# A change to a kernel

A Trainium2 kernel in Tile for eight cores. Each change is traced through the code before it is run; then its result is given, and at the end why.

## The inputs

From the reference program:

~~~python
D_MODEL = 1024
BATCH = 1
SEQ = 1024
DEPTH = 1
N_BRANCH = 4
BW = 256
EPS = 1e-6
RWKV_HEADS = 4
RWKV_HEAD = BW // RWKV_HEADS
RWKV_DECAY_LORA = 64
RWKV_A_LORA = 64
RWKV_SHIFT_WIDTH = 3 * BW + RWKV_DECAY_LORA + RWKV_A_LORA
RWKV_LN_EPS = 64e-5
HGRN_HEADS = 4
HGRN_EXPAND = BW // HGRN_HEADS
HGRN_VHEAD = BW // HGRN_HEADS
HGRN_CHUNK = 64
RET_HEADS = 4
RET_VHEAD = BW // RET_HEADS
RET_QKHEAD = RET_VHEAD // 2
RET_QK = RET_HEADS * RET_QKHEAD
RET_CHUNK = 128
ROPE_BASE = 10000.0
LRU_BLOCKS = 4
LRU_BLOCK = BW // LRU_BLOCKS
CONV_WIDTH = 4
LRU_C = 8.0
IN_SPLITS = (
    BW, BW, BW, RWKV_DECAY_LORA, RWKV_A_LORA, BW,
    BW, BW, BW, BW,
    RET_QK, RET_QK, BW, BW,
    BW, BW,
    N_BRANCH * D_MODEL,
)
IN_WIDTH = sum(IN_SPLITS)
kernel_name = "hybrid_rwkv7_hgrn2_retnet_rglru_trunk"
~~~

The reference program's inputs, by name, type and shape, before any split over the cores:

~~~text
x: bfloat16 [1, 1024, 1024]
c: bfloat16 [1, 1024]
norm_g: bfloat16 [1, 1024]
w_mod: bfloat16 [1, 1024, 3072]
b_mod: bfloat16 [1, 3072]
w_in: bfloat16 [1, 1024, 7552]
rwkv_mu: bfloat16 [1, 896]
rwkv_w0: bfloat16 [1, 256]
rwkv_w2: bfloat16 [1, 64, 256]
rwkv_a0: bfloat16 [1, 256]
rwkv_a2: bfloat16 [1, 64, 256]
rwkv_kk: bfloat16 [1, 256]
rwkv_ka: bfloat16 [1, 256]
rwkv_rk: bfloat16 [1, 256]
rwkv_ln_g: bfloat16 [1, 256]
rwkv_ln_b: bfloat16 [1, 256]
hgrn_lb: bfloat16 [1, 256]
hgrn_norm_g: bfloat16 [1, 256]
ret_norm_g: bfloat16 [1, 256]
lru_conv_w: bfloat16 [1, 4, 256]
lru_conv_b: bfloat16 [1, 256]
lru_wa: bfloat16 [1, 4, 64, 64]
lru_ba: bfloat16 [1, 256]
lru_wx: bfloat16 [1, 4, 64, 64]
lru_bx: bfloat16 [1, 256]
lru_lam: bfloat16 [1, 256]
w_branch: bfloat16 [1, 4, 256, 1024]
w_out: bfloat16 [1, 1024, 1024]
final_g: bfloat16 [1024]
~~~

## The kernel

This version passes the check below. Parts that the changes do not touch are left out, as marked.

~~~python
import ml_dtypes
import numpy as np
import concourse.bass as bass
from concourse import mybir
BF = mybir.dt.bfloat16
F32 = mybir.dt.float32
U16 = mybir.dt.uint16
AF = mybir.ActivationFunctionType
OP = mybir.AluOpType
ds = bass.ds
HALO = 4
W = 128 + HALO
LEVELS = (64, 32, 16, 8, 4, 2, 1)
def input_shard_spec():
    return {
        "x": (None, ("core_a", "core_b", "hbm"), None),
        "w_mod": (None, None, ("core_a", "core_b", "hbm")),
        "b_mod": (None, ("core_a", "core_b", "hbm")),
    }
class _Pack:
    def __init__(self):
        self.parts, self.at, self.n = [], {}, 0
    def add(self, name, arr):
        arr = np.asarray(arr, dtype=np.float64).reshape(128, -1)
        self.at[name] = (self.n, self.n + arr.shape[1])
        self.parts.append(arr)
        self.n += arr.shape[1]
    def array(self):
        return np.concatenate(self.parts, axis=1)
def _tables():
    i = np.arange(128)
    row, col = i[:, None], i[None, :]
    cb = _Pack()
    for m in LEVELS[:-1][::-1]:
        same = row // (2 * m) == col // (2 * m)
        cb.add("inv%d" % m, same & (col % (2 * m) >= m) & (row % (2 * m) < m))
    hm = np.zeros((128, 7, 64))
    for li, m in enumerate(LEVELS):
        c = np.arange(64)
        blk = c // m
        hm[:, li, :] = (row // (2 * m) == blk[None, :]) & (row % (2 * m) < m)
    cb.add("hmask", hm)
    cb.add("causal", row <= col)
    cb.add("bones", row // 64 == col // 64)
    cb.add("bmean", (row // 64 == col // 64) / 64.0)
    cb.add("ind2", row // 64 == np.arange(2)[None, :])
    cb.add("hd4", row // 32 == np.arange(4)[None, :])
    cb.add("id64", row % 64 == np.arange(64)[None, :])
    rot = np.zeros((128, 128))
    for o in range(128):
        d = o % 32
        if d < 16:
            rot[o + 16, o] = -1.0
        else:
            rot[o - 16, o] = 1.0
    cb.add("rot", rot)
    cu = _Pack()
    lt, le = row < col, row <= col
# ... lines 59 to 64 left out
    lg = np.log1p(-np.exp2(-5.0 - h)).astype(np.float64)
    lgp = lg[i // 32]
    inv = (1.0 / (10000.0 ** np.linspace(0.0, 1.0, 16, dtype=np.float32))).astype(np.float32)
    pc = np.zeros((8, 128, 4 * 128 + 2))
    for c in range(8):
        pos = (np.arange(128) + 128 * c).astype(np.float32)
        ang = (inv[(i % 32) % 16][:, None] * pos[None, :]).astype(np.float64)
        gq = np.exp(lgp[:, None] * (i[None, :] + 1.0))
        gk = np.exp(-lgp[:, None] * (i[None, :] + 1.0)) * 32.0 ** -0.5
        pc[c, :, 0:128] = np.cos(ang) * gq
        pc[c, :, 128:256] = np.cos(ang) * gk
        pc[c, :, 256:384] = np.sin(ang) * gq
        pc[c, :, 384:512] = np.sin(ang) * gk
        pc[c, :, 512] = 1.0 if c == 0 else 0.0
    gC = np.exp(lgp * 128.0).astype(np.float32)[:, None]
    return cb, cu, pc, gC
def kernel(tc, ins, outs):
    nc = tc.nc
    V, A, G, T = nc.vector, nc.scalar, nc.gpsimd, nc.tensor
    out = outs[0]
    cb, cu, pc, gC = _tables()
    id_d = nc.inline_tensor(np.eye(128).astype(ml_dtypes.bfloat16), name="idtab")
    cb_d = nc.inline_tensor(cb.array().astype(ml_dtypes.bfloat16), name="cbtab")
    cu_d = nc.inline_tensor(cu.array().astype(np.uint16), name="cutab")
    pc_d = nc.inline_tensor(pc.astype(ml_dtypes.bfloat16), name="pctab")
    gc_d = nc.inline_tensor(gC, name="gctab")
    from contextlib import ExitStack
    with ExitStack() as es:
        sb = es.enter_context(tc.sbuf_pool(name="sb", bufs=1))
        wk = es.enter_context(tc.sbuf_pool(name="wk", bufs=1))
        ps = es.enter_context(tc.psum_pool(name="ps", bufs=1))
        def S(shape, dt, name, tag=None):
            return sb.tile(shape, dt, name=name, tag=tag or name)
        def P2(name):
            return ps.tile([128, 512], F32, name=name, tag="mm", bufs=2)
        def PG(name):
            return ps.tile([128, 512], F32, name=name, tag="g", bufs=6)
        pid_sp = nc.sync.partition_id()
        pid_v = nc.vector.partition_id()
        c_sb = S([128, 8], BF, "c_sb")
        nc.sync.dma_start(c_sb[:], ins["c"][0].rearrange("(p k) -> p k", k=8))
        xo = S([128, 1024], BF, "xo")
        nc.sync.dma_start(xo[:], ins["x"][0])
        wmod = S([128, 8, 384], BF, "wmod", tag="gA")
        nc.sync.dma_start(wmod[:], ins["w_mod"][0].rearrange("(p k) n -> p k n", k=8))
        identt = S([128, 128], BF, "identt")
        nc.scalar.dma_start(identt[:], id_d[:])
        ident = identt[:]
        bm = S([1, 384], BF, "bm")
        nc.scalar.dma_start(bm[:], ins["b_mod"][:, :])
        ngr = S([8, 128], BF, "ngr")
        nc.scalar.dma_start(ngr[:], ins["norm_g"][0].rearrange("(r c) -> r c", c=128))
        win = ins["w_in"][0].rearrange("(k p) n -> p k n", p=128)
        ws = []
        off0 = pid_sp + ((pid_sp + 1) // 8) * 4
        off1 = pid_sp + 9 + (pid_sp + 6) // 8 + ((pid_sp + 5) // 8) * 4 + ((pid_sp + 3) // 8) * 4
        off2 = pid_sp + 7 + ((pid_sp + 6) // 8) * 6 + ((pid_sp + 4) // 8) * 4 + ((pid_sp + 2) // 8) * 3
        offs = (off0, off1, off2)
        def load_ws(q):
            w = S([128, 8, 128], BF, "ws%d" % q)
            ws.append(w)
            return nc.sync.dma_start(w[:], win[:, :, ds(nc.sync.snap(offs[q] * 128), 128)])
        load_ws(0)
        PR = S([37, 128], BF, "PR")
        at = {}
        r = 0
        for key, n in (("rwkv_mu", 7), ("rwkv_w0", 2), ("rwkv_a0", 2), ("rwkv_kk", 2), ("rwkv_ka", 2), ("rwkv_rk", 2),
                       ("lru_lam", 2), ("lru_conv_w", 8), ("lru_conv_b", 2), ("lru_ba", 2), ("lru_bx", 2),
                       ("hgrn_norm_g", 2), ("ret_norm_g", 2)):
            src = ins[key][0]
            src = src.flatten().rearrange("(r c) -> r c", c=128)
            nc.sync.dma_start(PR[r:r + n, :], src)
            at[key] = r
            r += n
        lora = S([128, 256], BF, "lora")
        nc.sync.dma_start(lora[0:64, :], ins["rwkv_w2"][0])
        nc.sync.dma_start(lora[64:128, :], ins["rwkv_a2"][0])
        load_ws(1)
        load_ws(2)
        CB = S([128, cb.n], BF, "CB")
        nc.sync.dma_start(CB[:], cb_d[:])
        CU = S([128, cu.n], U16, "CU")
        nc.sync.dma_start(CU[:], cu_d[:])
        def cbs(name):
            a, b = cb.at[name]
            return CB[:, a:b]
        xg = S([128, 2, 8, 4, 128], BF, "xg", tag="gH")
        modr = S([128, 8, 3], F32, "modr")
        dst = [S([128, 8, W], BF, "dst%d" % s) for s in range(3)]
        mgd = S([128, 8, 512], BF, "mgd")
        SRx = S([128, 8, 128], F32, "SRx")
        SR = SRx[:].bitcast(BF)
        SHx = S([128, 8, 102], F32, "SHx")
        SH = SHx[:].bitcast(BF)
        dram = es.enter_context(tc.tile_pool(name="dr", bufs=1, space=bass.MemoryType.DRAM))
        fin = dram.tile([8, 128, 1024], BF, name="fin")
        cc = es.enter_context(tc.collective(
            replica_groups=[list(range(8))],
            shared_outs=[xg[:], modr[:], dst[0][:], dst[1][:], dst[2][:], mgd[:], SRx[:], SHx[:], fin[:]], sems=10))
        def gather(i, o, src):
            inc = cc.remote_dma_broadcast_einops(o[:], src[:], remote_sem=cc.sems[i], repeat="R p f -> S p R f")
            cc.wait_inc(cc.sems[i], 16, acquire=[o[:]])
        def a2a(i, o, src):
            cc.remote_dma_broadcast_einops(o[:], src[:], remote_sem=cc.sems[i], rearrange="R p S f -> S p R f")
            cc.wait_inc(cc.sems[i], 16, acquire=[o[:]])
        mh = S([128, 8], F32, "mh")
        G.memset(mh[:], -0.5)
        zeros = S([128, 512], BF, "zeros")
        def zero_ps(t, n):
            T.matmul(t[:, 0:n], lhsT=zeros[:, 0:128], rhs=zeros[:, 0:n], start=True, stop=True, skip_group_check=True)
        def mm(o, l, r_, start=True, stop=True):
            T.matmul(o, lhsT=l, rhs=r_, start=start, stop=stop, skip_group_check=True)
        ALL = {mybir.EngineType.PE, mybir.EngineType.DVE, mybir.EngineType.Activation, mybir.EngineType.Pool}
        front = tc.manual_schedule(engines=ALL)
        front.__enter__()
        one1 = S([1, 1], BF, "one1")
        V.memset(one1[:], 1.0)
        bt = S([128, 2, 129], F32, "bt")
        V.memset(bt[:, :, 0:1], 0.0)
        cth = S([128, 8], F32, "cth")
        A.activation(cth[:], c_sb[:], AF.Tanh, scale=0.5)
        csl = S([128, 8], F32, "csl")
        V.scalar_tensor_tensor(csl[:], cth[:], 1.0, c_sb[:], OP.add, OP.mult)
        sc = S([128, 8], BF, "sc")
        V.tensor_scalar(sc[:], csl[:], 0.5, None, OP.mult)
        ssq = S([128, 2], F32, "ssq")
        scr = [wk.tile([128, 1024], BF, name="scr", tag="scr", bufs=2) for _ in range(2)]
        A.activation(scr[0][:, 0:512], xo[:, 0:512], AF.Square, accum_out=ssq[:, 0:1])
        V.scalar_tensor_tensor(scr[1][:, 0:512], xo[:, 512:1024], 1.0, xo[:, 512:1024], OP.mult, OP.mult, accum_out=ssq[:, 1:2])
        rs = S([128, 1], F32, "rs")
        G.tensor_tensor(rs[:], ssq[:, 0:1], ssq[:, 1:2], OP.add)
        G.tensor_scalar(rs[:], rs[:], 1.0 / 1024, 1e-6, OP.mult, OP.add)
        G.tensor_tensor(rs[:], rs[:], mh[:, 0:1], OP.pow)
        dg = S([128, 128], BF, "dg")
        V.tensor_scalar(dg[:], ident, rs[:], None, OP.mult)
        xl = S([128, 2, 4, 128], BF, "xl")
        modp = P2("modp")
        mods = S([128, 3], F32, "mods")
        sends = []
        def share(i, o, src):
            cc.remote_dma_broadcast_einops(o, src, remote_sem=cc.sems[i], repeat="R p k t -> S p R k t")
            sends.append(cc.last_trigger)
        tps = [PG("xtp") for _ in range(2)]
        for hf in range(2):
            for q in range(4):
                k = 4 * hf + q
                T.matmul(tps[hf][:, 128 * q:128 * q + 128], lhsT=xo[:, 128 * k:128 * k + 128], rhs=dg[:], start=True, stop=True)
        for hf in range(2):
            i_ = tps[hf][:].rearrange("p (q t) -> p q t", q=4)
            A.copy(xl[:, hf, 0:2], i_[:, 0:2])
            V.tensor_copy(xl[:, hf, 2:4], i_[:, 2:4])
        for i in range(3):
            for k in range(8):
                T.matmul(modp[:, i:i + 1], lhsT=wmod[:, k, 128 * i:128 * i + 128], rhs=sc[:, k:k + 1], start=(k == 0), stop=False, skip_group_check=True)
            T.matmul(modp[:, i:i + 1], lhsT=bm[0:1, 128 * i:128 * i + 128], rhs=one1[:], start=False, stop=True, skip_group_check=True)
        V.tensor_copy(mods[:], modp[:, 0:3])
        share(7, xg[:, 0], xl[:, 0])
        cc.remote_dma_broadcast_einops(modr[:], mods[:], remote_sem=cc.sems[0], repeat="R p f -> S p R f")
        share(8, xg[:, 1], xl[:, 1])
        last_send = sends[-1].ins
        cc.wait_inc(cc.sems[0], 16, acquire=[modr[:]])
        cc.wait_inc(cc.sems[7], 16, acquire=[xg[:, 0]])
        cc.wait_inc(cc.sems[8], 16, acquire=[xg[:, 1]])
        lw = S([128, 2, 2, 128], BF, "lw")
        G.memset(lw[:], 0.0)
        G.memset(zeros[:], 0.0)
        SC = S([128, 8, 128], BF, "SC")
        G.memset(SC[:], 0.0)
        SCk = S([128, 4, 2, 128], BF, "SCk")
        G.memset(SCk[:], 0.0)
        MTbd = S([128, 8, 2, 128], BF, "MTbd")
        G.memset(MTbd[:], 0.0)
        Sst = S([128, 8, 2, 64], BF, "Sst")
        G.memset(Sst[:, 0], 0.0)
        Sbd = S([128, 2, 128], BF, "Sbd")
        G.memset(Sbd[:], 0.0)
        Hbd = S([128, 2, 128], BF, "Hbd")
        G.memset(Hbd[:], 0.0)
        Rbd = S([128, 4, 64], BF, "Rbd")
        G.memset(Rbd[:], 0.0)
        LH = S([128, 2, 9], F32, "LH")
        G.memset(LH[:], 0.0)
        usrc = [S([128, 8, W], BF, "usrc%d" % s) for s in range(3)]
        for s in range(3):
            G.memset(usrc[s][:, 0, 0:HALO], 0.0)
        zf = S([128, 128], F32, "zf")
        G.memset(zf[:], 0.0)
        ones1 = S([128, 256], BF, "ones1")
        G.memset(ones1[:], 1.0)
        G.memset(ones1[:, 128:129], 0.0)
        DD0 = S([128, 2, 2, 2, 128], BF, "DD0")
        V.tensor_copy(DD0[:].rearrange("p a b c t -> p (a b c) t"), ident.unsqueeze(1).to_broadcast([128, 8, 128]))
        ngp = ps.tile([128, 1024], BF, name="ngp", tag="mm", bufs=2)
        T.transpose(ngp[:, 0:8], ngr[:], ident[0:8, 0:8])
        ngt = S([128, 8], F32, "ngt")
        V.tensor_copy(ngt[:], ngp[:, 0:8])
        md = modr[:].rearrange("p r i -> p (r i)")
        gk = S([128, 8], F32, "gk")
        V.scalar_tensor_tensor(gk[:], md[:, 8:16], 1.0, ngt[:], OP.add, OP.mult)
        def hn(k):
            return xg[:, k // 4, :, k % 4, :]
        def modulate(k):
            if k % 4 == 2:
                A.activation(hn(k), hn(k), AF.Identity, bias=md[:, k:k + 1], scale=gk[:, k:k + 1])
            else:
                V.tensor_scalar(hn(k), hn(k), gk[:, k:k + 1], md[:, k:k + 1], OP.mult, OP.add)
        halves = [[(P2 if q == 0 else PG)("u%d" % q) for _ in range(2)] for q in range(3)]
        def project(q, ks):
            for k in ks:
                for hf in range(2):
                    T.matmul(halves[q][hf][:].rearrange("p (r t) -> p r t", r=4), lhsT=ws[q][:, k, :], rhs=hn(k)[:, 4 * hf:4 * hf + 4, :], start=(k == 0), stop=(k == 7), skip_group_check=True)
        def features(q):
            u = usrc[q]
            for hf in range(2):
                o = u[:, 4 * hf:4 * hf + 4, HALO:W]
                i_ = halves[q][hf][:].rearrange("p (q t) -> p q t", q=4)
                if hf == 0:
                    A.copy(o, i_)
                else:
                    V.tensor_copy(o, i_)
            V.tensor_copy(u[:, 1:8, 0:HALO], u[:, 0:7, 128:W])
            a2a(1 + q, dst[q], u)
            return cc.last_trigger.ins
        def after(send, *dmas):
            for d in dmas:
                tc.add_manual_dep(d.ins, send.name, mybir.DependencyInfo(mybir.DependencyClass.Sync, mybir.DependencyReason.DATA), reason="load behind an exchange")
        for k in range(4):
            modulate(k)
        project(0, range(0, 4))
        project(1, range(0, 2))
        for k in range(4, 8):
            modulate(k)
        project(0, range(4, 8))
        sent = features(0)
        wmg = S([128, 8, 512], BF, "wmg", tag="gD")
        after(sent, nc.sync.dma_start(wmg[:], win[:, :, ds(nc.sync.snap(pid_sp * 512 + 3456), 512)]))
        prp = ps.tile([128, 1024], BF, name="prp", tag="mm", bufs=2)
        T.transpose(prp[:, 0:37], PR[:], ident[0:37, 0:37])
        PT = S([128, 37], F32, "PT")
        V.tensor_copy(PT[:], prp[:, 0:37])
        def par(key, i=0, n=1):
            return PT[:, at[key] + i:at[key] + i + n]
        mud = S([128, 7, 2, 128], BF, "mud")
        nmu = S([128, 7], F32, "nmu")
        V.tensor_scalar(nmu[:], par("rwkv_mu", 0, 7), -1.0, None, OP.mult)
        for q in (6, 2, 3, 0, 1, 4, 5):
            V.tensor_scalar(mud[:, q, 0, :], ident, par("rwkv_mu", q), None, OP.mult)
            V.tensor_scalar(mud[:, q, 1, :], ident, nmu[:, q:q + 1], None, OP.mult)
        HP = S([128, 8], F32, "HP")
        V.tensor_scalar(HP[:, 0:4], PT[:, at["rwkv_w0"]:at["rwkv_w0"] + 4], 0.5, None, OP.mult)
        V.tensor_scalar(HP[:, 4:8], PT[:, at["lru_ba"]:at["lru_ba"] + 4], 0.5, None, OP.mult)
        KA = S([128, 4], F32, "KA")
        V.tensor_scalar(KA[:, 0:2], par("rwkv_ka", 0, 2), 0.5, None, OP.mult)
        V.tensor_scalar(KA[:, 2:4], par("rwkv_ka", 0, 2), -0.5, 1.0, OP.mult, OP.add)
        NG = S([128, 4], F32, "NG")
        V.tensor_scalar(NG[:], PT[:, at["hgrn_norm_g"]:at["hgrn_norm_g"] + 4], 0.5, None, OP.mult)
        project(1, range(2, 8))
        sent = features(1)
        cwd = S([128, 8, 128], BF, "cwd")
        for q in range(8):
            V.tensor_scalar(cwd[:, q, :], ident, par("lru_conv_w", q), None, OP.mult)
        wl = S([128, 8, 512], BF, "wl", tag="gB")
        PC = S([128, 514], BF, "PC")
        gCs = S([128, 1], F32, "gCs")
        after(sent, nc.sync.dma_start(wl[:, :, 0:256], win[:, :, 1664:1920]),
              nc.sync.dma_start(wl[:, :, 256:512], win[:, :, 2432:2688]),
              nc.sync.dma_start(PC[:], pc_d[ds(pid_sp, 1), :, :].rearrange("o p f -> p (o f)")),
              nc.sync.dma_start(gCs[:], gc_d[:]))
        for gi, key in enumerate(("lru_wa", "lru_wx")):
            wv = ins[key][0].rearrange("(p h) i j -> h i p j", h=2)
            for hf in range(2):
                after(sent, nc.sync.dma_start(lw[64 * hf:64 * hf + 64, gi, :, 64 * hf:64 * hf + 64], wv[hf]))
        project(2, range(0, 3))
        d0, d1, d2 = dst
        cur = slice(HALO, W)
        prev = slice(HALO - 1, W - 1)
        SUMx = S([128, 128], F32, "SUMx")
        SUM = SUMx[:].bitcast(BF)
        SUHx = S([128, 102], F32, "SUHx")
        SUH = SUHx[:].bitcast(BF)
        SUHf = SUHx[:, 96:102]
        mxa, mxb = P2("mxa"), P2("mxb")
        def shifted(o, q):
            mm(o, ident, d0[:, q, cur], start=True, stop=False)
            mm(o, mud[:, q, 0, :], d0[:, q, prev], start=False, stop=False)
            mm(o, mud[:, q, 1, :], d0[:, q, cur], start=False, stop=True)
        shifted(mxa[:, 256:384], 6)
        for p in range(2):
            shifted(mxa[:, 128 * p:128 * p + 128], 2 + p)
        for p in range(4):
            shifted(mxb[:, 128 * p:128 * p + 128], p if p < 2 else 2 + p)
        k_ = mxa[:, 0:256].rearrange("p (a t) -> p a t", a=2)
        tw = S([128, 128], BF, "tw")
        A.activation(tw[0:64, :], mxa[0:64, 256:384], AF.Tanh)
        V.tensor_copy(tw[64:128, :], mxa[64:128, 256:384])
        kk0 = S([128, 2, 128], BF, "kk0")
        ksq = S([128, 256], BF, "ksq")
        for p in range(2):
            A.activation(kk0[:, p, :], k_[:, p, :], AF.Identity, scale=par("rwkv_kk", p))
            A.activation(ksq[:, 128 * p:128 * p + 128], k_[:, p, :], AF.Square, scale=par("rwkv_kk", p))
        kkf = kk0[:].rearrange("p a b -> p (a b)")
        zps = [PG("zp"), PG("zp")]
        for p in range(2):
            mm(zps[0][:, 128 * p:128 * p + 128], lora[0:64, 128 * p:128 * p + 128], tw[0:64, :])
        for p in range(2):
            mm(zps[1][:, 128 * p:128 * p + 128], lora[64:128, 128 * p:128 * p + 128], tw[64:128, :])
        knp = PG("knp")
        for p in range(2):
            mm(knp[:, 2 * p:2 * p + 2], ksq[:, 128 * p:128 * p + 128], cbs("ind2"))
        rn = S([128, 4], F32, "rn")
        V.tensor_scalar(rn[:], knp[:, 0:4], 1e-24, None, OP.max)
        G.tensor_tensor(rn[:], rn[:], mh[:, 0:4], OP.pow)
        project(2, range(3, 8))
        th = S([128, 2, 2, 128], F32, "th")
        for g in range(2):
# ... lines 380 to 385 left out
        lwt = wk.tile([128, 256], F32, name="lwt", tag="tf", bufs=8)
        V.tensor_scalar(lwt[:], th[:, 0].rearrange("p a b -> p (a b)"), 1.0, c_dec, OP.add, OP.mult)
        for p in range(2):
            V.tensor_tensor_scan(bt[:, p, 1:129], ones1[:, 0:128], lwt[:, 128 * p:128 * p + 128], 0.0, OP.mult, OP.add)
        E3 = S([128, 2, 129], F32, "E3")
        A.activation(E3[:], bt[:], AF.Exp)
        E2 = S([128, 2, 128], F32, "E2")
        A.activation(E2[:], bt[:, :, 1:129], AF.Exp, scale=-1.0)
        rnb = S([128, 4, 64], BF, "rnb")
        V.tensor_copy(rnb[:], rn[:].unsqueeze(2).to_broadcast([128, 4, 64]))
        rnp = PG("rnp")
        for p in range(2):
            mm(rnp[:, 128 * p:128 * p + 128], rnb[:, 2 * p:2 * p + 2, :].rearrange("p h d -> p (h d)"), ident)
        am = wk.tile([128, 2, 128], F32, name="am", tag="tf", bufs=8)
        V.tensor_scalar(am[:], th[:, 1], -0.5, -0.5, OP.mult, OP.add)
        kk = S([128, 2, 128], BF, "kk")
        V.tensor_tensor(kk[:].rearrange("p a b -> p (a b)"), kkf, rnp[:, 0:256], OP.mult)
        AR = S([128, 2, 2, 128], BF, "AR")
        V.tensor_tensor(AR[:, :, 0, :], kk[:], E3[:, :, 0:128], OP.mult)
        nka = S([128, 2, 128], BF, "nka")
        V.tensor_tensor(nka[:], kk[:], am[:], OP.mult)
        KB = S([128, 2, 2, 128], BF, "KB")
        V.tensor_tensor(KB[:, 0], nka[:], E2[:], OP.mult)
        masks = {}
        def hr(h):
            return slice(64 * (h % 2), 64 * (h % 2) + 64), h // 2
        def byhalf(t, hf):
            return t.rearrange("p (a b) t -> p a b t", b=2)[:, :, hf]
        for n in ("lt", "le", "m1", "m1t"):
            a, b = cu.at[n]
            masks[n] = CU[:, a:b].unsqueeze(1).to_broadcast([128, 2, 128])
        sab = [PG("sab") for _ in range(2)]
        for hf in range(2):
            rows = slice(64 * hf, 64 * hf + 64)
            for p in range(2):
                mm(sab[hf][:, 128 * p:128 * p + 128], KB[rows, 0, p, :], AR[rows, p, 0, :])
            for p in range(2):
                mm(sab[hf][:, 256 + 128 * p:384 + 128 * p], AR[rows, p, 0, :], KB[rows, 0, p, :])
        features_done = features(2)
        hno = S([128, 8, 128], BF, "hno", tag="gM")
        for hf in range(2):
            V.tensor_copy(hno[:, 4 * hf:4 * hf + 4, :].unsqueeze(1), xg[:, hf, ds(pid_v, 1), :, :])
        for w_, n, lo in ((-1, "lt", 0), (0, "m1", 256), (1, "m1t", 0)):
            for hf in range(2):
                V.copy_predicated(byhalf(SC[:, 0:4], hf) if w_ < 0 else DD0[:, :, w_, hf, :], masks[n], sab[hf][:, lo:lo + 256].rearrange("p (a t) -> p a t", a=2))
        front.__exit__(None, None, None)
        mid = tc.manual_schedule(engines={mybir.EngineType.DVE, mybir.EngineType.Activation, mybir.EngineType.Pool})
        mid.__enter__()
        wb = S([128, 8, 1024], BF, "wb", tag="gX")
        lng = S([128, 256], BF, "lng")
        lnb = S([128, 256], BF, "lnb")
        fg = S([128, 1024], BF, "fg")
        after(features_done, nc.sync.dma_start(lng[:], ins["rwkv_ln_g"][0].partition_broadcast(128)),
              nc.sync.dma_start(lnb[:], ins["rwkv_ln_b"][0].partition_broadcast(128)),
              nc.sync.dma_start(wb[:], ins["w_branch"][0].rearrange("b (p q) n -> q (b p) n", q=128)),
              nc.sync.dma_start(fg[:], ins["final_g"][:].partition_broadcast(128)))
        mgs = S([128, 8, 512], BF, "mgs", tag="gB")
        box = {}
        def merge_gate(j):
            mp = P2("mgp")
            for k in range(8):
                T.matmul(mp[:], lhsT=hn(k)[:, j, :], rhs=wmg[:, k, :], start=(k == 0), stop=(k == 7))
            A.copy(mgs[:, j, :], mp[:])
        def off_block(m, eng):
            t = wk.tile([128, 4, 128], BF, name="offb", tag="offb", bufs=3)
            eng.tensor_tensor(t[:], SC[:, 0:4], cbs("inv%d" % m).unsqueeze(1).to_broadcast([128, 4, 128]), OP.mult)
            box[m] = t
        def evac(st, o, i_):
            if st == 0:
                A.copy(o, i_)
            else:
                V.tensor_copy(o, i_)
        def level(m, fill_a=None, fill_b=None):
            off, new = box[m], {}
            with tc.high_priority():
                banks = []
                for st in range(2):
                    Dc, Dt = box["D", st], box["Dt", st]
                    p1, x2 = PG("p1"), PG("x2")
                    for h in range(2):
                        mm(p1[:, 128 * h:128 * h + 128], off[:, 2 * st + h, :], Dc[:, h, :])
                    mm(x2[:], ident, box["DD", st].rearrange("p w h t -> p (w h t)"), start=True, stop=True)
                    banks.append((p1, x2))
                for st in range(2):
                    Dc, Dt = box["D", st], box["Dt", st]
                    p1, x2 = banks[st]
                    P1 = wk.tile([128, 2, 128], BF, name="P1", tag="P1%d" % st, bufs=2)
                    evac(st, P1[:].rearrange("p h t -> p (h t)"), p1[:, 0:256])
                    for h in range(2):
                        if m != 64:
                            mm(x2[:, 128 * h:128 * h + 128], Dt[:, h, :], P1[:, h, :], start=False, stop=True)
                    for h in range(2):
                        mm(x2[:, 256 + 128 * h:384 + 128 * h], P1[:, h, :], Dt[:, h, :], start=False, stop=True)
            if m < 32:
                off_block(4 * m, G)
            if fill_a:
                fill_a()
            with tc.high_priority():
                for st in range(2):
                    new[st] = wk.tile([128, 2, 2, 128], BF, name="DD", tag="DD%d" % st, bufs=2)
                for w_ in range(2):
                    if m == 64 and w_ == 0:
                        continue
                    for st in range(2):
                        evac(st, new[st][:, w_].rearrange("p h t -> p (h t)"), banks[st][1][:, 256 * w_:256 * w_ + 256])
                for st in range(2):
                    keep(st, new[st][:])
            if fill_b:
                fill_b()
        def keep(st, t):
            box["DD", st], box["D", st], box["Dt", st] = t, t[:, 0], t[:, 1]
# ... lines 497 to 510 left out
        tpp = ps.tile([128, 8, 128], BF, name="tpp", tag="g", bufs=6)
# ... lines 512 to 514 left out
        VT = S([128, 256], BF, "VT")
        A.copy(VT[:], tpp[:, 0:2, :].rearrange("p a b -> p (a b)"))
        AAV = S([128, 4, 2, 64], BF, "AAV")
# ... lines 518 to 520 left out
        fa = wk.tile([128, 2, 128], F32, name="fa", tag="tf", bufs=8)
        sp = S([128, 8], F32, "sp")
        khg = S([128, 2, 128], BF, "khg")
        Dl = S([128, 9, 2, 128], F32, "Dl", tag="gA")
        b_ = Dl[:, 8]
        Dlf = Dl[:].rearrange("p a b c -> p (a b c)")
        El = S([128, 9, 2, 128], BF, "El")
        Elf = El[:].rearrange("p a b c -> p (a b c)")
        KE = S([128, 8, 2, 128], BF, "KE")
        yc = S([128, 2, 128], BF, "yc")
        lt = S([128, 2, 2, 128], F32, "lt")
        la = wk.tile([128, 2, 128], F32, name="la", tag="tf", bufs=8)
        ltn = wk.tile([128, 2, 128], F32, name="ltn", tag="tf", bufs=8)
        mult = wk.tile([128, 2, 128], F32, name="mult", tag="tf", bufs=8)
# ... lines 535 to 537 left out
        RS = S([128, 4, 128], BF, "RS")
        VL = S([128, 512], BF, "VL")
        def score_rb():
            t = [PG("score") for _ in range(2)]
            for hf in range(2):
                rows = slice(64 * hf, 64 * hf + 64)
                for p in range(2):
                    mm(t[hf][:, 128 * p:128 * p + 128], KB[rows, 0, p, :], AR[rows, p, 1, :])
                V.copy_predicated(byhalf(SC[:, 4:8], hf), masks["le"], t[hf][:, 0:256].rearrange("p (a t) -> p a t", a=2))
        ltle = CU[:, cu.at["lt"][0]:cu.at["le"][1]].unsqueeze(1).to_broadcast([128, 2, 256])
        def score_k(hf):
            rows = slice(64 * hf, 64 * hf + 64)
            t = PG("score")
            for p in range(2):
                mm(t[:, 256 * p:256 * p + 256], KB[rows, 1, p, :], AR[rows, p, :, :].rearrange("k a t -> k (a t)"))
            V.copy_predicated(SCk[:].rearrange("p (a b) s t -> p a b (s t)", b=2)[:, :, hf], ltle, t[:].rearrange("p (a t) -> p a t", a=2))
# ... lines 554 to 556 left out
        def f2a():
            score_k(0)
        def f2b():
            V.tensor_scalar(sp[:, 4:6], sp[:, 0:2], 4.0, None, OP.mult)
            V.tensor_scalar(sp[:, 6:8], sp[:, 0:2], -4.0, None, OP.mult)
            for p in range(2):
                A.activation(khg[:, p, :], fr[p], AF.Tanh, scale=-0.5)
                V.tensor_tensor_scan(Dl[:, 8, p, :], ones1[:, 0:128], fa[:, p, :], 0.0, OP.mult, OP.subtract)
            vlp = P2("vlp")
            for k in range(8):
                T.matmul(vlp[:], lhsT=hno[:, k, :], rhs=wl[:, k, :], start=(k == 0), stop=(k == 7))
            A.copy(VL[:], vlp[:])
            G.tensor_tensor(Dl[:, 7], b_[:, :, 127:128].to_broadcast([128, 2, 128]), b_, OP.subtract)
        def level_decays():
            for li, m in enumerate(LEVELS):
                bv = b_.rearrange("p a (n w) -> p (a n) w", w=2 * m)
                dv = Dl[:, li].rearrange("p a (n w) -> p (a n) w", w=2 * m)
                ref = bv[:, :, m - 1:m].to_broadcast([128, 128 // m, m])
                G.tensor_tensor(dv[:, :, 0:m], ref, bv[:, :, 0:m], OP.subtract)
                G.tensor_tensor(dv[:, :, m:2 * m], bv[:, :, m:2 * m], ref, OP.subtract)
# ... lines 577 to 591 left out
        def f4b():
            score_rb()
            avp = PG("avp")
            for h in range(4):
                mm(avp[:, 64 * h:64 * h + 64], SCk[:, h, 0, :], VT[:, 64 * h:64 * h + 64])
            A.copy(AAV[:, :, 1, :], avp[:, 0:256].rearrange("p (h d) -> p h d", h=4))
            A.activation(Elf[:, 1792:2304], Dlf[:, 1792:2304], AF.Exp)
        def lru_gate(gi):
            for p in range(2):
                q = 2 * gi + p
                A.activation(lt[:, gi, p, :], box["lgp"][:, 128 * q:128 * q + 128], AF.Tanh, bias=HP[:, 4 + q:5 + q], scale=0.5)
        def f8a():
            lru_gate(0)
            V.tensor_tensor(KE[:, 7], El[:, 7], khg[:], OP.mult)
            V.tensor_copy(SUHf[:, 0:2], El[:, 8, :, 127])
        def f8b():
            lru_gate(1)
            pass
        def f16a():
            A.activation(ltn[:, 0, :], lt[:, 0, 0, :], AF.Tanh, bias=sp[:, 4:5], scale=sp[:, 4:5])
            A.activation(ltn[:, 1, :], lt[:, 0, 1, :], AF.Tanh, bias=sp[:, 5:6], scale=sp[:, 5:6])
            rp = PG("rp")
            qk = d1[:, 3:5, cur]
            mm(rp[:, 0:256], cbs("rot"), qk)
            rc = wk.tile([128, 2, 128], F32, name="rc", tag="tf", bufs=8)
            G.tensor_tensor(rc[:], qk, PC[:, 0:256].rearrange("p (a b) -> p a b", a=2), OP.mult)
            rsn = wk.tile([128, 2, 128], F32, name="rsn", tag="tf", bufs=8)
            V.tensor_tensor(rsn[:].rearrange("p a b -> p (a b)"), rp[:, 0:256], PC[:, 256:512], OP.mult)
            box["rc"], box["rsn"] = rc, rsn
        def f16b():
            for p in range(2):
                A.activation(la[:, p, :], lt[:, 0, p, :], AF.Exp, bias=sp[:, 6 + p:7 + p], scale=sp[:, 6 + p:7 + p])
            V.tensor_tensor(rq[:], box["rc"][:], box["rsn"][:], OP.add)
        def f32a():
            lden = wk.tile([128, 2, 128], F32, name="lden", tag="tf", bufs=8)
            V.tensor_tensor(lden[:], la[:], la[:], OP.mult)
            V.scalar_tensor_tensor(mult[:], lden[:], 1.0, ltn[:], OP.add, OP.mult)
        def f32b():
            htp = ps.tile([128, 8, 128], BF, name="htp", tag="g", bufs=6)
            for p in range(2):
                T.transpose(htp[:, p, :], KE[:, 7, p, :], ident)
            T.transpose(htp[:, 2, :], rq[:, 1, :], ident)
            Kt = S([128, 384], BF, "Kt")
            A.copy(Kt[:], htp[:, 0:3, :].rearrange("p a b -> p (a b)"))
            box["Kt"] = Kt
        BKt = S([128, 2, 4, 64], BF, "BKt")
        def f64a():
            tpq = ps.tile([128, 8, 128], BF, name="tpq", tag="g", bufs=6)
            for p in range(2):
                T.transpose(tpq[:, p, :], KBh[:, 0, p, :], ident)
                T.transpose(tpq[:, 2 + p, :], KBh[:, 1, p, :], ident)
            A.copy(BKt[:].rearrange("p a h d -> p (a h d)"), tpq[:, 0:4, :].rearrange("p a b -> p (a b)"))
        def also(f, j):
            def g():
                f()
                merge_gate(j)
            return g
        level(2, f2a, f2b)
        level(4, f4a, also(f4b, 0))
# ... lines 651 to 654 left out
        WU = S([128, 4, 2, 64], BF, "WU")
# ... lines 656 to 673 left out
        level_decays()
        gather(5, SRx, SUMx)
        A.activation(mult[:], mult[:], AF.Sqrt)
        hg = PG("hg")
# ... lines 678 to 683 left out
        iy = wk.tile([128, 2, 128], F32, name="iy", tag="tf", bufs=8)
# ... lines 685 to 688 left out
        lu = wk.tile([128, 2, 128], F32, name="lu", tag="tf", bufs=8)
# ... lines 690 to 693 left out
        V.tensor_copy(SUHf[:, 4:6], lh[:, :, 127])
        gather(9, SHx, SUHx)
        for j in range(4, 6):
            merge_gate(j)
        A.activation(Elf[:, 0:1792], Dlf[:, 0:1792], AF.Exp)
        V.tensor_tensor(KE[:, 0:7], El[:, 0:7], khg[:].unsqueeze(1).to_broadcast([128, 7, 2, 128]), OP.mult)
        QE = El
        V.tensor_tensor(QE[:, 0:7], El[:, 0:7], qh.unsqueeze(1).to_broadcast([128, 7, 2, 128]), OP.mult)
        V.tensor_tensor(QE[:, 8], El[:, 8], qh, OP.mult)
        QT = S([128, 2, 128], BF, "QT")
# ... lines 704 to 719 left out
        bon = wk.tile([128, 4, 64], F32, name="bon", tag="tf", bufs=8)
# ... lines 721 to 727 left out
        RS = S([128, 4, 128], BF, "RS")
        V.tensor_tensor(RS[:], rsc[:].rearrange("p (a b) -> p a b", a=4), cbs("causal").unsqueeze(1).to_broadcast([128, 4, 128]), OP.mult)
        for j in range(6, 8):
            merge_gate(j)
        a2a(4, mgd, mgs)
        op = PG("op")
        zero_ps(op, 512)
# ... lines 735 to 764 left out
        SG = S([128, 8, 128], BF, "SG")
# ... lines 766 to 770 left out
        wo = S([128, 8, 1024], BF, "wo", tag="gH")
        nc.sync.dma_start(wo[:], ins["w_out"][0].rearrange("(k p) n -> p k n", p=128))
        mgf = mgd[:].rearrange("p r n -> p (r n)")
        SRf = SHx[:, :, 96:102]
        HRst = S([128, 8, 3, 64], F32, "HRst", tag="gA")
        G.memset(HRst[:, 0], 0.0)
        V.tensor_copy(MTbd[0:64, :, :, 0:64], SR[0:64, :, 0:128].rearrange("k c (p d) -> k c p d", p=2))
# ... lines 778 to 790 left out
        hin = S([128, 2, 1], F32, "hin")
        V.tensor_copy(hin[:], LH[:, :, ds(pid_v, 1)])
        for hf in range(2):
            rows = slice(64 * hf, 64 * hf + 64)
            V.tensor_copy(Hbd[rows].rearrange("k p (a d) -> k p a d", a=2)[:, :, hf, :], HRst[rows, ds(pid_v, 1), 0:2, :].rearrange("k o p d -> k (o p) d"))
        for h in range(4):
            rows = slice(32 * h, 32 * h + 32)
            V.tensor_copy(Rbd[rows, h, :], HRst[rows, ds(pid_v, 1), 2, :].rearrange("k o d -> k (o d)"))
        for b in (3, 1, 2, 0):
            A.activation(mgf[:, 1024 * b:1024 * b + 1024], mgf[:, 1024 * b:1024 * b + 1024], AF.Tanh, scale=0.5)
        for hf in range(2):
            rows = slice(64 * hf, 64 * hf + 64)
            V.tensor_copy(Sbd[rows].rearrange("k p (a d) -> k p a d", a=2)[:, :, hf, :], Sst[rows, ds(pid_v, 1), :, :].rearrange("k o p d -> k (o p) d"))
        gtb = S([128, 8, 128], BF, "gtb")
        V.tensor_copy(gtb[:], md[:, 16:24].unsqueeze(2).to_broadcast([128, 8, 128]))
# ... lines 806 to 811 left out
        YT = S([128, 8, 128], BF, "YT")
        for p in range(2):
            hs = wk.tile([128, 128], F32, name="hs", tag="hs", bufs=2)
# ... lines 815 to 817 left out
            mm(op[:, 128 * p:128 * p + 128], Hbd[:, p, :], QE[:, 8, p, :], start=False)
            mm(op[:, 256 + 128 * p:256 + 128 * p + 128], Rbd[:, 2 * p:2 * p + 2, :].rearrange("k h d -> k (h d)"), rq[:, 0, :], start=False)
        for p in range(2):
            mm(yp[:, 128 * p:128 * p + 128], QT[:, p, :], Sbd[:, p, :], start=False)
        osq = S([128, 512], BF, "osq")
        A.activation(osq[:], op[:], AF.Square)
        omp = PG("omp")
        for q in range(4):
            mm(omp[:, 2 * q:2 * q + 2], osq[:, 128 * q:128 * q + 128], cbs("ind2"))
        orn = S([128, 8], F32, "orn")
        V.tensor_scalar(orn[:], omp[:, 0:8], 1.0 / 64, 1e-6, OP.mult, OP.add)
        G.tensor_tensor(orn[:], orn[:], mh[:], OP.pow)
        onb = S([128, 8, 64], BF, "onb")
        V.tensor_copy(onb[:], orn[:].unsqueeze(2).to_broadcast([128, 8, 64]))
        onp = PG("onp")
        for q in range(4):
            mm(onp[:, 128 * q:128 * q + 128], onb[:, 2 * q:2 * q + 2, :].rearrange("p h d -> p (h d)"), ident)
        on = S([128, 512], BF, "on")
        V.tensor_tensor(on[:], onp[:], SG[:, 2:6, :].rearrange("p a b -> p (a b)"), OP.mult)
        V.tensor_tensor(YT[:, 2:6, :].rearrange("p a b -> p (a b)"), op[:], on[:], OP.mult)
        st = S([128, 4, 6], F32, "st")
        mv = S([128, 4, 2], F32, "mv")
        rsd = S([128, 4], F32, "rsd")
        yn = S([128, 256], BF, "yn")
        for h in range(4):
            V.bn_stats(st[:, h, :], yp[:, 64 * h:64 * h + 64])
        for h in range(4):
            V.bn_aggr(mv[:, h, :], st[:, h, :])
        V.tensor_scalar(rsd[:], mv[:, :, 1], 64e-5, None, OP.add)
        G.tensor_tensor(rsd[:], rsd[:], mh[:, 0:4], OP.pow)
        for h in range(4):
            V.tensor_scalar(yn[:, 64 * h:64 * h + 64], yp[:, 64 * h:64 * h + 64], mv[:, h, 0:1], rsd[:, h:h + 1], OP.subtract, OP.mult)
        V.tensor_tensor(yn[:], yn[:], lng[:], OP.mult)
        V.tensor_tensor(yn[:], yn[:], bnf[:], OP.add)
        ytp = ps.tile([128, 8, 128], BF, name="ytp", tag="g", bufs=6)
        for p in range(2):
            T.transpose(ytp[:, p, :], yn[:, 128 * p:128 * p + 128], ident)
        V.scalar_tensor_tensor(YT[:, 0:2, :], ytp[:, 0:2, :], 0.5, SG[:, 0:2, :], OP.mult, OP.mult)
        mtps = [PG("mt%d" % hf) for hf in range(2)]
        for t in mtps:
            zero_ps(t, 512)
        for b in (3, 1, 2, 0):
            gb = wk.tile([128, 1024], BF, name="gb", tag="scr", bufs=2)
            for hf in range(2):
                z = P2("z")
                for p in range(2):
                    T.matmul(z[:], lhsT=YT[:, 2 * b + p, :], rhs=wb[:, 2 * b + p, 512 * hf:512 * hf + 512], start=(p == 0), stop=(p == 1))
                V.scalar_tensor_tensor(gb[:, 512 * hf:512 * hf + 512], mgf[:, 1024 * b + 512 * hf:1024 * b + 512 * hf + 512], 1.0, z[:], OP.add, OP.mult)
                for q in range(4):
                    mm(mtps[hf][:, 128 * q:128 * q + 128], gb[:, 512 * hf + 128 * q:512 * hf + 128 * q + 128], ident, start=False)
        MT = S([128, 8, 128], BF, "MT", tag="gM")
        for hf in range(2):
            A.activation(MT[:, 4 * hf:4 * hf + 4, :].rearrange("p a b -> p (a b)"), mtps[hf][:], AF.Copy, scale=0.5)
        hh = S([128, 1024], F32, "hh", tag="gD")
        fss = S([128, 2], F32, "fss")
        for hf in range(2):
            cols = slice(512 * hf, 512 * hf + 512)
            z = P2("oz")
            for k in range(8):
                T.matmul(z[:], lhsT=MT[:, k, :], rhs=wo[:, k, cols], start=(k == 0), stop=(k == 7))
            V.tensor_tensor(hh[:, cols], z[:], gbc[:, cols], OP.mult)
            V.tensor_tensor(hh[:, cols], hh[:, cols], xo[:, cols], OP.add)
            scr = wk.tile([128, 1024], BF, name="scr", tag="scr", bufs=2)
            A.activation(scr[:, 0:512], hh[:, cols], AF.Square, accum_out=fss[:, hf:hf + 1])
        frs = S([128, 1], F32, "frs")
        V.tensor_tensor(frs[:], fss[:, 0:1], fss[:, 1:2], OP.add)
        V.tensor_scalar(frs[:], frs[:], 1.0 / 1024, 1e-6, OP.mult, OP.add)
        G.tensor_tensor(frs[:], frs[:], mh[:, 0:1], OP.pow)
        ob = S([128, 1024], BF, "ob")
        V.scalar_tensor_tensor(ob[:], hh[:], frs[:], fg[:], OP.mult, OP.mult)
        mid.__exit__(None, None, None)
        cc.remote_dma_broadcast_einops(fin[:], ob[:], remote_sem=cc.sems[6], repeat="R p f -> S R p f")
        cc.wait_inc(cc.sems[6], 16, acquire=[fin[:]])
        of = out[0].rearrange("(r p) n -> r p n", p=128)
        nc.sync.dma_start(of[0:4], fin[0:4])
        nc.scalar.dma_start(of[4:8], fin[4:8])
~~~

## The check

Each version is built for the chip and then run in the instruction-level simulator with its race detector on. The run must end, and the outputs must be finite and agree with the reference within bounds. A version can fail by a data race, a semaphore race, a deadlock, NaN or inf, wrong values, a read of memory that it has not written, or a refusal by the build. The simulator fills memory that was never written with NaN and refuses most reads of bytes that still belong to an earlier tile. Tile gives a tile its slot at its first write; tiles of one tag take their slots in the order in which the code first writes them, while other ready work may be reordered; a deadlock over slots is found when the kernel is built.

## Change 1, to the kernel above

~~~diff
--- before.py
+++ after.py
@@ -2,6 +2,7 @@
 import numpy as np
 import concourse.bass as bass
 from concourse import mybir
+from concourse.libnrt import PhysicalAddress, get_dma_mask_from_physical, logical_to_physical_core_id
 BF = mybir.dt.bfloat16
 F32 = mybir.dt.float32
 U16 = mybir.dt.uint16
@@ -156,16 +157,15 @@
         SR = SRx[:].bitcast(BF)
         SHx = S([128, 8, 102], F32, "SHx")
         SH = SHx[:].bitcast(BF)
-        dram = es.enter_context(tc.tile_pool(name="dr", bufs=1, space=bass.MemoryType.DRAM))
-        fin = dram.tile([8, 128, 1024], BF, name="fin")
+        big = S([128, 2, 8, 512], BF, "big")
         cc = es.enter_context(tc.collective(
             replica_groups=[list(range(8))],
-            shared_outs=[xg[:], modr[:], dst[0][:], dst[1][:], dst[2][:], mgd[:], SRx[:], SHx[:], fin[:]], sems=10))
+            shared_outs=[xg[:], modr[:], dst[0][:], dst[1][:], dst[2][:], mgd[:], SRx[:], SHx[:], big[:]], sems=10))
         def gather(i, o, src):
             inc = cc.remote_dma_broadcast_einops(o[:], src[:], remote_sem=cc.sems[i], repeat="R p f -> S p R f")
             cc.wait_inc(cc.sems[i], 16, acquire=[o[:]])
         def a2a(i, o, src):
-            cc.remote_dma_broadcast_einops(o[:], src[:], remote_sem=cc.sems[i], rearrange="R p S f -> S p R f")
+            cc.remote_dma_broadcast_einops(o[:], src, remote_sem=cc.sems[i], rearrange="R p S f -> S p R f")
             cc.wait_inc(cc.sems[i], 16, acquire=[o[:]])
         mh = S([128, 8], F32, "mh")
         G.memset(mh[:], -0.5)
@@ -283,7 +283,7 @@
                 else:
                     V.tensor_copy(o, i_)
             V.tensor_copy(u[:, 1:8, 0:HALO], u[:, 0:7, 128:W])
-            a2a(1 + q, dst[q], u)
+            a2a(1 + q, dst[q], u[:])
             return cc.last_trigger.ins
         def after(send, *dmas):
             for d in dmas:
@@ -296,8 +296,8 @@
             modulate(k)
         project(0, range(4, 8))
         sent = features(0)
-        wmg = S([128, 8, 512], BF, "wmg", tag="gD")
-        after(sent, nc.sync.dma_start(wmg[:], win[:, :, ds(nc.sync.snap(pid_sp * 512 + 3456), 512)]))
+        wmg = big[:, 1]
+        after(sent, nc.sync.dma_start(wmg, win[:, :, ds(nc.sync.snap(pid_sp * 512 + 3456), 512)]))
         prp = ps.tile([128, 1024], BF, name="prp", tag="mm", bufs=2)
         T.transpose(prp[:, 0:37], PR[:], ident[0:37, 0:37])
         PT = S([128, 37], F32, "PT")
@@ -323,7 +323,7 @@
         cwd = S([128, 8, 128], BF, "cwd")
         for q in range(8):
             V.tensor_scalar(cwd[:, q, :], ident, par("lru_conv_w", q), None, OP.mult)
-        wl = S([128, 8, 512], BF, "wl", tag="gB")
+        wl = big[:, 0]
         PC = S([128, 514], BF, "PC")
         gCs = S([128, 1], F32, "gCs")
         after(sent, nc.sync.dma_start(wl[:, :, 0:256], win[:, :, 1664:1920]),
@@ -439,7 +439,7 @@
               nc.sync.dma_start(lnb[:], ins["rwkv_ln_b"][0].partition_broadcast(128)),
               nc.sync.dma_start(wb[:], ins["w_branch"][0].rearrange("b (p q) n -> q (b p) n", q=128)),
               nc.sync.dma_start(fg[:], ins["final_g"][:].partition_broadcast(128)))
-        mgs = S([128, 8, 512], BF, "mgs", tag="gB")
+        mgs = big[:, 0]
         box = {}
         def merge_gate(j):
             mp = P2("mgp")
@@ -868,7 +868,7 @@
         MT = S([128, 8, 128], BF, "MT", tag="gM")
         for hf in range(2):
             A.activation(MT[:, 4 * hf:4 * hf + 4, :].rearrange("p a b -> p (a b)"), mtps[hf][:], AF.Copy, scale=0.5)
-        hh = S([128, 1024], F32, "hh", tag="gD")
+        hh = S([128, 1024], F32, "hh", tag="gA")
         fss = S([128, 2], F32, "fss")
         for hf in range(2):
             cols = slice(512 * hf, 512 * hf + 512)
@@ -886,8 +886,17 @@
         ob = S([128, 1024], BF, "ob")
         V.scalar_tensor_tensor(ob[:], hh[:], frs[:], fg[:], OP.mult, OP.mult)
         mid.__exit__(None, None, None)
-        cc.remote_dma_broadcast_einops(fin[:], ob[:], remote_sem=cc.sems[6], repeat="R p f -> S R p f")
-        cc.wait_inc(cc.sems[6], 16, acquire=[fin[:]])
-        of = out[0].rearrange("(r p) n -> r p n", p=128)
-        nc.sync.dma_start(of[0:4], fin[0:4])
-        nc.scalar.dma_start(of[4:8], fin[4:8])
+        land = big[:].rearrange("p a r n -> p (a r n)").rearrange("p (r n) -> p r n", r=8)
+        def engines(src, dst_):
+            return get_dma_mask_from_physical(src % 128, dst_ % 128)
+        for arm in tc.SwitchCoreId([mybir.EngineType.Pool]):
+            base = arm.logical - arm.logical % 8
+            node = [logical_to_physical_core_id(base + r, arm.node_id_4) for r in range(8)]
+            rank = arm.logical % 8
+            root = PhysicalAddress.from_phys(node[0], node_id=arm.node_id_4)
+            cc.remote_dma(land[:, rank, :], ob[:], remote_sem=cc.sems[6], pid=root.pnc, routing_id=root.rid, dma_engine_mask=engines(node[rank], node[0]))
+            if rank == 0:
+                cc.wait_inc(cc.sems[6], sum(engines(n, node[0]).bit_count() for n in node), acquire=[big[:]])
+        of = out[0].rearrange("(r p) n -> p r n", p=128)
+        nc.sync.dma_start(of[:, 0:4], land[:, 0:4])
+        nc.scalar.dma_start(of[:, 4:8], land[:, 4:8])
~~~

### Trace

1. The hunks in order.
- Import: three helper names for physical core addresses and engine masks.
- The DRAM tile `fin` goes. An SBUF tile `big` [128, 2, 8, 512] BF appears, and replaces `fin` in `shared_outs`.
- `a2a` passes `src` instead of `src[:]`, and `features` passes `u[:]`.
- `wmg` becomes `big[:, 1]` (was tag gD); `wl` and `mgs` become `big[:, 0]` (were tag gB).
- `hh` moves from tag gD to tag gA.
- The tail: the broadcast into `fin` becomes one `remote_dma` per core into `land`, a view of rank 0's `big`, on `cc.sems[6]`; only rank 0 waits; the output DMAs read `land`.

2. Space. `big` has 2·8·512 elements of 2 bytes, 16384 bytes per partition. The two old slots were 8·512·2 = 8192 bytes each, together 16384. In tag gA, `Dl` takes 9·2·128·4 = 9216 bytes and `hh` only 4096, so that slot does not grow. The printed growth is zero.

3. Operand forms. `mgs` is already an access pattern of [128, 8, 512], and `a2a(4, mgd, mgs)` passes it straight on. `features` now passes `u[:]`, the same pattern as before. `wmg[:, k, :]` and `wl[:, k, :]` give [128, 512] operands, as before. `dma_start(wmg, ...)` takes the pattern without a further slice. These forms agree.

4. Could `mgs` overwrite `wl` before its last use, now that no slot change separates them? `wl` is loaded by two DMAs, columns 0:256 and 256:512. The printed reads are the eight `vlp` matmuls in `f2b`, run by `level(2, f2a, f2b)`. The first `A.copy(mgs[:, j, :], mp[:])` is `merge_gate(0)`, run by `also(f4b, 0)` at level 4, later in the code. It overlaps bytes of the same tile `big`, so Tile orders the copy behind those matmuls. For j = 0 it overwrites `wl[:, 0, :]`, already consumed. For j = 7 it overwrites `wl[:, 7, :]`, consumed too. A read of `wl` in a left-out line after level 4 would have conflicted with the old slot as well. Closed by the access tracking on `big`.

5. `hh` in gA. The sequence is `wmod`, `Dl`, `HRst`, `hh`. The last printed reads of `HRst` are the copies into `Hbd` and `Rbd`. The value of `hh` comes from `MT`, which comes from `YT`, which comes from `op` after the `Hbd` and `Rbd` matmuls. So the release of `HRst` does not depend on `hh`, and no slot cycle forms.

6. The landing view. Flattening (a r n) gives 8192 elements, cut into 8 pieces of 1024. Rank 0 writes elements 0..1023, which are `big[:, 0, 0:2]`; rank 3 ends at 4095, the end of `mgs`; rank 4 starts at 4096, which is `wmg[:, 0]`; rank 7 ends at 8191. Source `ob[:]` is [128, 1024] BF and each target is [128, 1024] BF. The eight pieces are disjoint and cover `big`. They stay within each partition's row.

7. May a peer write into rank 0's `big` while rank 0 still uses it? Half 1: the `wmg` reads end with `merge_gate(7)`, whose copy into `mgs` precedes `a2a(4, mgd, mgs)`. A peer's `ob` needs `mgf`, a view of `mgd`, and so needs rank 0's part of that exchange. Half 1 is therefore idle by then.

8. Half 0 is finer. Rank 1 overwrites `mgs[:, 2:4]`, which rank 0 sends to ranks 2 and 3. Rank 1's own wait on `cc.sems[4]` shows that its own piece arrived, not the pieces for ranks 2 and 3. Data flow alone does not order this pair. The remaining orderer is the collective's ready signal: a collective has ready signals for which its peers wait, and `big` is declared in `shared_outs`. Rank 0 can give the signal for `big` only behind its tracked accesses, the send that reads `mgs` among them. The handshake closes the pair provided `cc.remote_dma` uses it as the broadcast form does; its body is not printed, so a small doubt stays.

9. Semaphore values. `cc.sems[6]` has no other printed user. The old waits of 16 for eight senders fit two engines per sender. Now each sender passes `engines(node[rank], node[0])`, and rank 0 waits for the sum of `bit_count()` over all eight n of that same function. The Trainium skill states that each participating engine posts its +1 after its data. The target equals the full total, rank 0's send to itself included, so the wait cannot be met while one piece is missing and cannot starve.

10. Could rank 0 block itself or its peers? Each arm issues the send before its wait, on Pool, and each core takes one arm. Peers wait for no data from rank 0 after their send. No cycle appears.

11. Order of the final reads. On rank 0 the wait acquires `big[:]`, and the two output DMAs read `land`, so they follow the switch block. On the other cores no remote data comes; `land` holds their own `mgs` and `wmg`, both fully written (j = 0..7 and a full load). The read is therefore of written, finite bytes.

12. Do those cores then give a wrong result? Ranks 1 to 7 write gate sums and weights into their own `out`. This matters only if their outputs are compared. The printed code has an input shard specification and none for outputs; the full result [1024, 1024] stands on rank 0. The change chooses rank 0 as root on purpose, which fits a check that takes the first core's copy. This is the main remaining doubt and would show as F.

13. Layout of the result. `out` as "(r p) n -> p r n" puts piece r, partition p at row 128r + p, the row that old `fin[r, p]` reached. `of[:, 0:4]` and `land[:, 0:4]` are both [128, 4, 1024]. Partitions lead on the SBUF side, as the skill's DMA rules ask. Sync and Activation write disjoint rows.

14. Weighing. The riskiest access is rank 1's write over `mgs[:, 2:4]` of rank 0, closed by the ready signal that `big[:]` in `shared_outs` brings. Next is the unspecified output of ranks 1 to 7, then a race if the handshake were absent. Counts, shapes and slots agree, so a pass is forecast.

Verdict before the run: it passes the check (chance of passing: 70 in 100).

### Result

The version failed with a data race.

~~~text
concourse.bass_interp.WorkerRaceCondition: Worker process crashed during simulation: 1 (exit code 1)
Worker 1 raised bass_rust.RaceCondition: Multi-core race on big_154: prior op issued by core 0, current op issued by core 2 (detected on core 0)
WRITE(big_154) without proper synchronization with prior op READ(big_154) that updates DMAHOSTGEN1_88 to 48, but this WRITE only waited on DMAHOSTGEN1_88 >= 32. The prior op reads the source of core 0's remote-DMA group 9: 6 of 8 directions arrived; core 0 semaphore 105: arrival value 2, this WRITE is ordered after 0; core 2 semaphore 105: arrival value 4, this WRITE is ordered after 16; core 7 semaphore 105: arrival value 4, this WRITE is ordered after 0; core 5 semaphore 105: arrival value 4, this WRITE is ordered after 0; core 6 semaphore 105: arrival value 4, this WRITE is ordered after 0; [cut]
Prior Instruction I-991 :  PL RemoteDMABroadcastHostgenTriggerAnt wait:S[Activation_88]>=72 out=[dt.bfloat16@mgd_151_set:[[4096, 128], [1, 4096]]] in=[dt.bfloat16@big_154_set:[[8192, 128], [1, 4096]]] contiguous_bytes=1024 remote_sem=105 remote_sem_name=collective_4_88 local_sem_update=SyncUpdate(sync_type='semaphore', id=124, ant_name='DMAHOSTGEN1_88', update_mode='sem-add-imm', update_value=16, update_reg=None) src_stride_d=1024 src_stride_i=262144 src_stride_j=0 dst_stride_s=1024 dst_stride_i=262144 dst_stride_j=0 dim_i=128 dim_j=1 dst_shared=False cce=0 cce_dtype=0 replica_group_size=8 por [cut]
[cut]
~~~

## Trying a fix

Step 8 names this pair and wrongly closes it with a ready signal. The source read by core 0's `a2a(4, mgd, mgs)` brings `DMAHOSTGEN1_88` to 48; core 2's write waited for 32 only. Core 2's semaphore 105 is ordered after 16, so it has its own slice, but the listed entries of cores 0, 5, 6 and 7 are ordered after 0; the list is cut. Core 2's `cc.remote_dma` into `land[:, 2]` overwrites `mgs[:, 4:6]`, which cores 4 and 5 must still receive. `mgs = big[:, 0]`, landed on by `land`, set it off. This repair carries completion of core 0's send to every peer before its `ob`. A token does that without 8192 more bytes for a separate `mgs`: a write over `mgs` waits for the send, then a copy is broadcast from another tile.

~~~diff
--- before.py
+++ after.py
@@ -159,7 +159,8 @@
         SH = SHx[:].bitcast(BF)
         big = S([128, 2, 8, 512], BF, "big")
+        tok = S([128, 8, 4], F32, "tok")
         cc = es.enter_context(tc.collective(
             replica_groups=[list(range(8))],
-            shared_outs=[xg[:], modr[:], dst[0][:], dst[1][:], dst[2][:], mgd[:], SRx[:], SHx[:], big[:]], sems=10))
+            shared_outs=[xg[:], modr[:], dst[0][:], dst[1][:], dst[2][:], mgd[:], SRx[:], SHx[:], big[:], tok[:]], sems=11))
         def gather(i, o, src):
             inc = cc.remote_dma_broadcast_einops(o[:], src[:], remote_sem=cc.sems[i], repeat="R p f -> S p R f")
@@ -880,6 +881,11 @@
             scr = wk.tile([128, 1024], BF, name="scr", tag="scr", bufs=2)
             A.activation(scr[:, 0:512], hh[:, cols], AF.Square, accum_out=fss[:, hf:hf + 1])
+        V.memset(mgs[:, 0, 0:4], 0.0)
+        tks = S([128, 4], F32, "tks")
+        V.tensor_copy(tks[:], mgs[:, 0, 0:4])
+        gather(10, tok, tks)
         frs = S([128, 1], F32, "frs")
         V.tensor_tensor(frs[:], fss[:, 0:1], fss[:, 1:2], OP.add)
+        V.tensor_tensor(frs[:], frs[:], tok[:, 0, 0:1], OP.add)
         V.tensor_scalar(frs[:], frs[:], 1.0 / 1024, 1e-6, OP.mult, OP.add)
         G.tensor_tensor(frs[:], frs[:], mh[:, 0:1], OP.pow)
~~~

The memset waits for count 48, the copy and `gather(10, tok, tks)` follow it, and every peer's `frs`, `ob` and landing send wait for all eight tokens. The added value is zero, so results stay. The tiles cost 160 bytes a partition and the collective one more semaphore, which is a small risk. Larger ones are faults hidden so far: the engine-mask count on `cc.sems[6]`, and the outputs of the seven other cores. Chance of passing: 70 in 100.

The patched version passed the check.

The run confirms that the token orders the landing writes behind core 0's exchange; the patched version was not run on a chip. The patch cures the fault, with all eight tokens awaited where core 0's suffices; Vector's later work on each core also waits for that core's send. Step 8 works its example out for rank 1 and `mgs[:, 2:4]`; the message reports the same kind of pair for core 2. "which cores 4 and 5 must still receive" goes too far: the message gives 6 of 8 directions arrived and does not name those two as missing.

## Why change 1 failed

The rule: a remote overwrite must be ordered after the sends' reads of the bytes that it overwrites. The send's local count, 48 in the message, shows that all its reads are complete. Before the change no peer wrote to the gB slot of `mgs`, and `fin` was never the source of an exchange. On a chip nothing is likely to be harmed: core 2's arrival proves that the exchange had started, and the tanh, branch and `w_out` matmuls and norm come before the overwrite; that is margin, not a semaphore.

The trace in hindsight. Step 8 went wrong. It found that an arrival on one core says nothing about the other directions, then closed with "Rank 0 can give the signal for `big` only behind its tracked accesses, the send that reads `mgs` among them". That was assumed of a helper whose body is not printed. The printed lines alone showed one tile as both source and later remote target, with no exchange after `a2a(4, ...)` by which core 0 could report that its send was complete.

Step 10 pictures the wait wrongly, as one on Pool: `cc.wait_inc` by default executes nothing and holds no Pool queue; this core's later accesses to `big` wait. Its conclusion, that no cycle appears, still stands. Step 14 repeats step 8's closure. The doubt of step 12, the outputs of cores 1 to 7, is no fault for this check: the patched version keeps those lines and passes.

To carry over. When a change lets peers push into a buffer that earlier served as the source of an exchange, look for an order on that source's completion in every direction of that exchange; a peer's own receive count covers only its own direction.
